# A change to a kernel

A Trainium2 kernel in Tile for eight cores. Each change is traced through the code before it is run; then its result is given, and at the end why.

## The inputs

From the reference program:

~~~python
D_MODEL = 1024
BATCH = 1
SEQ = 1024
DEPTH = 1
N_HEADS = 8
HEAD_DIM = 64
ATTN_WIDTH = N_HEADS * HEAD_DIM
IDX_HEADS = 8
IDX_DIM = 64
TOPK_MAX = 256
Q_BLOCK = 64
POOL_WIDTH = D_MODEL - ATTN_WIDTH
POOL_WINDOWS = (2, 4, 8, 16)
N_POOL_GROUPS = len(POOL_WINDOWS)
POOL_GROUP_DIM = POOL_WIDTH // N_POOL_GROUPS
D_FF = -(-8 * D_MODEL // (3 * 256)) * 256
ROPE_THETA = 10000.0
LN_EPS = 1e-5
ALPHA = (2.0 * DEPTH) ** 0.25
BETA = (8.0 * DEPTH) ** -0.25
N_MOD = 6
IN_SPLITS = (ATTN_WIDTH, ATTN_WIDTH, ATTN_WIDTH, POOL_WIDTH,
             IDX_HEADS * IDX_DIM, IDX_DIM, IDX_HEADS)
W_IN_COLS = sum(IN_SPLITS)
kernel_name = "hymba_dsa_pool_deepnorm_adaln"
_drawn_inputs = setup_float32
def setup_float32(seed: int = 0) -> dict:
    key = jax.random.key(0)
    ks = jax.random.split(key, 16)
    f32 = jnp.float32
    x = jax.random.normal(ks[0], (BATCH, SEQ, D_MODEL), f32)
    c = jax.random.normal(ks[1], (BATCH, D_MODEL), f32)
    w_mod = jax.random.normal(ks[2], (DEPTH, D_MODEL, N_MOD * D_MODEL), f32) * (0.5 * D_MODEL ** -0.5)
    b_mod = 0.02 * jax.random.normal(ks[3], (DEPTH, N_MOD * D_MODEL), f32)
    col_scale = np.concatenate([
        np.full(ATTN_WIDTH, 1.0), np.full(ATTN_WIDTH, 1.0),
        np.full(ATTN_WIDTH, BETA), np.full(POOL_WIDTH, BETA),
        np.full(IDX_HEADS * IDX_DIM, 1.0), np.full(IDX_DIM, 1.0), np.full(IDX_HEADS, 1.0)
    ]).astype(np.float32) * (D_MODEL ** -0.5)
    w_in = jax.random.normal(ks[4], (DEPTH, D_MODEL, W_IN_COLS), f32) * jnp.asarray(col_scale)
    w_pool = jax.random.normal(ks[5], (DEPTH, N_POOL_GROUPS, POOL_GROUP_DIM, POOL_GROUP_DIM), f32) * (POOL_GROUP_DIM ** -0.5)
    pool_scale = 1.0 + 0.1 * jax.random.normal(ks[6], (DEPTH, POOL_WIDTH), f32)
    w_o = jax.random.normal(ks[7], (DEPTH, D_MODEL, D_MODEL), f32) * (BETA * D_MODEL ** -0.5)
    ln1_g = 1.0 + 0.02 * jax.random.normal(ks[8], (DEPTH, D_MODEL), f32)
    ln1_b = 0.02 * jax.random.normal(ks[9], (DEPTH, D_MODEL), f32)
    w_gate = jax.random.normal(ks[10], (DEPTH, D_MODEL, D_FF), f32) * (D_MODEL ** -0.5)
    w_up = jax.random.normal(ks[11], (DEPTH, D_MODEL, D_FF), f32) * (BETA * D_MODEL ** -0.5)
    w_down = jax.random.normal(ks[12], (DEPTH, D_FF, D_MODEL), f32) * (BETA * D_FF ** -0.5)
    ln2_g = 1.0 + 0.02 * jax.random.normal(ks[13], (DEPTH, D_MODEL), f32)
    ln2_b = 0.02 * jax.random.normal(ks[14], (DEPTH, D_MODEL), f32)
    return {"x": x, "c": c, "w_mod": w_mod, "b_mod": b_mod, "w_in": w_in,
            "w_pool": w_pool, "pool_scale": pool_scale, "w_o": w_o,
            "ln1_g": ln1_g, "ln1_b": ln1_b, "w_gate": w_gate, "w_up": w_up,
            "w_down": w_down, "ln2_g": ln2_g, "ln2_b": ln2_b}
def setup_float32(seed=0):
    import zlib
    import numpy as np
    out = dict(_drawn_inputs(seed))
    spreads = {}
    factors = {'b_mod': 8.0,
     'pool_scale': 8.0,
     'ln1_g': 8.841,
     'ln1_b': 8.357,
     'ln2_g': 7.54,
     'ln2_b': 7.87}
    for name, (base, spread) in spreads.items():
        noise = np.random.default_rng([zlib.crc32(name.encode()), seed]).standard_normal(out[name].shape)
        drawn = base * np.exp(spread * noise) if base else spread * noise
        out[name] = __import__('jax').numpy.asarray(drawn.astype(out[name].dtype))
    for name, factor in factors.items():
        out[name] = (out[name] * factor).astype(out[name].dtype)
    return out
def setup_inputs():
    return {k: jnp.asarray(v).astype(jnp.bfloat16) for k, v in setup_float32(0).items()}
~~~

## The kernel

This version passes the check below.

~~~python
import numpy as np
import ml_dtypes
import concourse.bass as bass
from concourse import mybir
from concourse.libnrt import PhysicalAddress, get_dma_mask_from_physical, logical_to_physical_core_id
from concourse.kernels.custom_comms.operand import DstId, remote_transfer
from statistics import NormalDist
from contextlib import ExitStack, contextmanager
BF = mybir.dt.bfloat16
F32 = mybir.dt.float32
I16 = mybir.dt.int16
I32 = mybir.dt.int32
A = mybir.AluOpType
AF = mybir.ActivationFunctionType
AX = mybir.AxisListType
ET = mybir.EngineType
RG = [list(range(8))]
ALPHA = 2.0 ** 0.25
EPS = 1e-5
WINS = (2, 4, 8, 16)
BW = 8192
NIT = 8
def input_shard_spec():
    return {}
def _tables():
    bf = ml_dtypes.bfloat16
    pool = np.zeros((8, 128, 2, 512), np.float32)
    cap = np.zeros((8, 128, 1024), np.float32)
    csT = np.zeros((8, 128, 2, 128), np.float32)
    row = np.zeros((8, 128, 5), np.float32)
    nd = NormalDist()
    inv = 10000.0 ** (-np.arange(0, 64, 2) / 64.0)
    for r in range(8):
        tok = np.array([128 * j + 16 * r + i for j in range(8) for i in range(16)])
        prev = tok - 16
        for g, w in enumerate(WINS):
            for a in range(128):
                t = tok[a]
                cnt = min(t + 1, w)
                d = t - tok
                pool[r, :, 0, g * 128 + a] = ((d >= 0) & (d < w)) / cnt - (d == 0)
                d = t - prev
                pool[r, :, 1, g * 128 + a] = ((d >= 0) & (d < w) & (prev >= 0) & (d <= 16) & (tok // 128 == t // 128)) / cnt
        pool[r, :, 0, :] *= np.tile((tok[:, None] // 128 == tok[None, :] // 128), (1, 4))
        cap[r] = np.where(np.arange(1024)[None, :] <= tok[:, None], 32768.0, -32768.0)
        ang = tok[None, :] * inv[np.arange(128) % 32][:, None]
        csT[r, :, 0, :] = np.cos(ang)
        csT[r, :, 1, :] = np.sin(ang)
        for a, t in enumerate(tok):
            n = t + 1
            row[r, a, 0] = nd.inv_cdf(1 - min(256, 0.995 * n) / n) if n > 256 else 0.0
            row[r, a, 1] = 1.0 if n > 256 else 0.0
            row[r, a, 2] = 0.0 if n > 256 else -32768.0
            row[r, a, 4] = 1.0 / (8000.0 if 256 < n < 266 else 16000.0 if 256 < n < 292 else 32000.0)
            row[r, a, 3] = 0.0 if n > 256 else 2048.0
    rot = np.zeros((128, 128), np.float32)
    for m in range(128):
        b, d = m // 64 * 64, m % 64
        if d < 32:
            rot[b + d + 32, m] = -1.0
        else:
            rot[b + d - 32, m] = 1.0
    ident = np.zeros((128, 2, 128), np.float32)
    ident[:, 0] = np.eye(128)
    ident[:, 1] = rot
    i24 = np.tile(np.arange(1, 25, dtype=np.float32)[None, None], (8, 128, 1))
    return (pool.astype(bf), cap.astype(bf), csT.astype(bf), ident.astype(bf),
            np.concatenate([row, i24], 2).astype(np.float32))
def kernel(tc, ins, outs):
    nc = tc.nc
    t_pool, t_cap, t_cs, t_id, t_row = _tables()
    T_pool = nc.inline_tensor(t_pool, name="t_pool")
    T_cap = nc.inline_tensor(t_cap, name="t_cap")
    T_cs = nc.inline_tensor(t_cs, name="t_cs")
    T_id = nc.inline_tensor(t_id, name="t_id")
    T_row = nc.inline_tensor(t_row, name="t_row")
    x_d = ins["x"][0]
    wmod_d = ins["w_mod"][0].rearrange("(k p) n -> p k n", p=128)
    win_d = ins["w_in"][0].rearrange("(k p) n -> p k n", p=128)
    ld = nc.sync.dma_start
    la = nc.scalar.dma_start
    mm = nc.tensor.matmul
    V, S, G = nc.vector, nc.scalar, nc.gpsimd
    st = ExitStack()
    with st:
        P = st.enter_context(tc.sbuf_pool(name="P", bufs=1))
        ps = st.enter_context(tc.psum_pool(name="ps", bufs=1))
        st.enter_context(tc.manual_schedule(engines={ET.PE, ET.Activation, ET.DVE, ET.Pool, ET.SP}))
        def bank(shape=(128, 512), dt=F32):
            return ps.tile(list(shape), dt, name="mm", tag="mm", bufs=5)
        def w8(name, shape):
            return P.tile(list(shape), BF, name=name, tag="W8", bufs=9)
        def t_(name, shape, dt=BF, **kw):
            return P.tile(list(shape), dt, name=name, **kw)
        cT = t_("cT", [128, 8])
        la(out=cT[:], in_=ins["c"][0].rearrange("(k p) -> p k", p=128))
        ident = t_("ident", [128, 2, 128])
        w_ia = t_("w_ia", [128, 8, 584], tag="wia", bufs=1)
        for k in range(2):
            la(out=w_ia[:, k, :], in_=win_d[:, k, 2048:2632])
        la(out=ident[:], in_=T_id[:, :, :])
        pid = nc.sync.partition_id()
        def wm_tile(n):
            return P.tile([128, 8, 256], BF, name=n, tag="wm", bufs=2)
        brow = t_("brow", [1, 3, 256])
        hb = pid % 2
        goff = pid * 256 + 2048 + (pid // 4) * 2048
        def ld_mod(t, i, off):
            for k in range(0, 8, 2):
                ld(out=t[:, k:k + 2, :], in_=wmod_d[:, k:k + 2, bass.ds(off, 256)])
            ld(out=brow[:, i, :], in_=ins["b_mod"][0:1, bass.ds(off, 256)])
        def ld_win(t, c0, n=512):
            for k in range(8):
                ld(out=t[:, k, :], in_=win_d[:, k, c0:c0 + n])
        wmA = wm_tile("wmA")
        ld_mod(wmA, 0, pid * 256)
        x_own = t_("x_own", [128, 1024])
        xj = x_d.rearrange("(j q) d -> j q d", q=128)
        for k in range(2):
            ld(out=x_own[:, 512 * k:512 * k + 512], in_=xj[:, bass.ds(pid * 16, 16), 512 * k:512 * k + 512])
        cs = t_("cs", [128, 2, 128])
        for k in range(2, 8):
            ld(out=w_ia[:, k, :], in_=win_d[:, k, 2048:2632])
        ld(out=cs[:], in_=T_cs[bass.ds(pid, 1), :, :, :].rearrange("o p a b -> (o p) a b"))
        w_k, w_v, w_q, w_u = [w8(n, (128, 8, 512)) for n in ("w_k", "w_v", "w_q", "w_u")]
        ld_win(w_k, 512)
        rowt = t_("rowt", [128, 29], F32)
        ld(out=rowt[:], in_=T_row[bass.ds(pid, 1), :, :].rearrange("o p a -> (o p) a"))
        cap = t_("cap", [128, 1024], tag="e6", bufs=1)
        wmG = wm_tile("wmG")
        ld_mod(wmG, 1, goff)
        for k in range(2):
            ld(out=cap[:, 512 * k:512 * k + 512], in_=T_cap[bass.ds(pid, 1), :, 512 * k:512 * k + 512].rearrange("o p a -> (o p) a"))
        ld_win(w_q, 0)
        wo = t_("wo", [128, 8, 1024])
        wo_d = ins["w_o"][0].rearrange("(k p) n -> p k n", p=128)
        def ld_wo(ks, by_half):
            for a, b in [(a, b) for a in (range(2) if by_half else ks) for b in (ks if by_half else range(2))]:
                for k, s in (((b, a) if by_half else (a, b)),):
                    ld(out=wo[:, k, 512 * s:512 * s + 512], in_=wo_d[:, k, 512 * s:512 * s + 512])
        x_prev = t_("x_prev", [128, 1024], tag="e2", bufs=1)
        xo = x_d[112:1008, :].rearrange("(j q) d -> j q d", q=128)
        ptab = t_("ptab", [128, 2, 512], tag="e3", bufs=1)
        for k in range(2):
            c = slice(512 * k, 512 * k + 512)
            ld(out=x_prev[0:16, c], in_=x_d[bass.ds(((pid + 7) % 8) * 16, 16), c])
            ld(out=x_prev[16:128, c], in_=xo[:, bass.ds(pid * 16, 16), c])
            ld(out=ptab[:, k, :], in_=T_pool[bass.ds(pid, 1), :, k, :].rearrange("o p b -> (o p) b"))
        ld_win(w_v, 1024)
        wpool = t_("wpool", [128, 4, 128])
        psc = t_("psc", [128, 4])
        gTb = t_("gTb", [128, 2, 8])
        gb = t_("gb", [128, 4, 1024])
        wmB = wm_tile("wmB")
        ld_mod(wmB, 2, pid * 256 + 3072)
        ld(out=psc[:], in_=ins["pool_scale"][0].rearrange("(g d) -> d g", d=128))
        ld_win(w_u, 1536)
        ld(out=wpool[:], in_=ins["w_pool"][0].rearrange("g c d -> c g d"))
        ld_wo((4, 5, 6, 7), True)
        ld_wo((0, 1, 2, 3), False)
        for i, n in enumerate(("ln1_g", "ln1_b")):
            ld(out=gTb[:, i, :], in_=ins[n][0].rearrange("(k p) -> p k", p=128))
        kA = w8("kA", (128, 8, 4, 128))
        hp = w8("hp", (128, 8, 512))
        wgd = ins["w_gate"][0].rearrange("(k p) n -> p k n", p=128)
        wud = ins["w_up"][0].rearrange("(k p) n -> p k n", p=128)
        wdd = ins["w_down"][0].rearrange("(m p) n -> p m n", p=128)
        NT = (4, 4, 3)
        wg, wu, wd = [], [], []
        def ld_ffn():
            for i, n in enumerate(NT):
                wg.append(w8(f"wg{i}", (128, 8, 128 * n)))
                wu.append(w8(f"wu{i}", (128, 8, 128 * n)))
                for t, d in ((wg[i], wgd), (wu[i], wud)):
                    w = 1 if i < 2 else 2
                    for k in range(0, 8, w):
                        ld(out=t[:, k:k + w, :], in_=d[:, k:k + w, bass.ds(hb * 1408 + 512 * i, 128 * n)])
                if i == 0:
                    for e, nm in enumerate(("ln1_g", "ln1_b")):
                        ld(out=gb[:, e, :], in_=ins[nm][0:1, :].broadcast_to([128, 1024]))
            for i, n in enumerate(NT):
                wd.append(w8(f"wd{i}", (128, n, 1024)))
                for m in range(n):
                    ld(out=wd[i][:, m, :], in_=wdd[:, bass.ds(hb * 11 + 4 * i + m, 1), :].rearrange("p o n -> p (o n)"))
            for i, n in enumerate(("ln2_g", "ln2_b")):
                ld(out=gb[:, 2 + i, :], in_=ins[n][0:1, :].broadcast_to([128, 1024]))
        @contextmanager
        def gather(dst, src, pat, **sizes):
            with tc.collective(replica_groups=RG, shared_outs=[dst], sems=1) as cc:
                (rs,) = cc.sems
                n = cc.remote_dma_broadcast_einops(dst, src, remote_sem=rs, repeat=pat, sizes=sizes or None)
                yield
                cc.wait_inc(rs, n, acquire=[dst])
        def allgather(dst, src, pat, **sizes):
            with gather(dst, src, pat, **sizes):
                pass
        konst = t_("konst", [128, 2], F32)
        epst = konst[:, 0:1]
        G.memset(epst, EPS / ALPHA ** 2)
        zw = t_("zw", [128, 512], tag="rl", bufs=4)
        G.memset(zw[:], 0.0)
        hp5 = konst[:, 1:2]
        G.memset(hp5, 0.5)
        good = t_("good", [128, 12])
        gdf = t_("gdf", [128, 12], F32)
        one9 = t_("one9", [128, 1])
        G.memset(one9[:], 1.0)
        one1 = t_("one1", [1, 128])
        G.memset(one1[:], 1.0)
        ridx = t_("ridx", [128, 1024], F32)
        iqZ = t_("iqZ", [128, 8, 128], tag="e1", bufs=1)
        iqB = t_("iqB", [128, 4, 128])
        dgB = t_("dgB", [128, 4, 128])
        for z in (iqZ, iqB, dgB):
            G.memset(z[:], 0.0)
        G.iota(ridx[:], pattern=[[-1, 1024]], base=1024, channel_multiplier=0, allow_small_or_imprecise_dtypes=True)
        pT = P.tile([128, 8, 8, 128], BF, name="pT", tag="big16")
        for j in range(1, 8):
            G.memset(pT[:, j, :, 0:16 * j], 0.0)
        vA = t_("vA", [128, 8, 8, 65])
        vn = t_("vn", [128, 8, 65])
        G.memset(vn[:, :, 64:65], 1.0)
        sc = t_("sc", [128, 3, 8], F32)
        scb = t_("scb", [128, 8])
        S.activation(out=sc[:, 0, :], in_=cT[:], func=AF.Exp, scale=-1.0)
        V.tensor_scalar(out=sc[:, 1, :], in0=sc[:, 0, :], scalar1=1.0, scalar2=None, op0=A.add)
        V.reciprocal(out=sc[:, 2, :], in_=sc[:, 1, :])
        V.tensor_tensor(out=scb[:], in0=sc[:, 2, :], in1=cT[:], op=A.mult)
        scbb = t_("scbb", [128, 8, 128])
        def warm(n):
            pz = bank()
            for _ in range(n):
                mm(pz[:], lhsT=zw[:, 0:128], rhs=zw[:], start=True, stop=True)
        def mod_cols(w, i, dst, ev):
            pm = bank()
            mod_mm(w, i, pm)
            mine = t_(f"mine{i}", [128, 2], F32)
            ev(mine[:], pm[:, 0:2])
            allgather(dst[:], mine[:], "R p f -> S p R f")
        def mod_mm(w, i, pm):
            for c in range(2):
                for k in range(8):
                    mm(pm[:, c:c + 1], lhsT=w[:, k, 128 * c:128 * c + 128], rhs=scb[:, k:k + 1], start=k == 0, stop=False)
                mm(pm[:, c:c + 1], lhsT=brow[:, i, 128 * c:128 * c + 128], rhs=one1[:, 0:1], start=False, stop=True)
        S.copy(scbb[:], scb[:].unsqueeze(2).broadcast_to([128, 8, 128]))
        warm(9)
        modT = t_("modT", [128, 8, 2], F32)
        mod_cols(wmA, 0, modT, V.tensor_copy)
        mT = modT[:].rearrange("p r c -> p (r c)")
        warm(3)
        ptr = [ps.tile([128, 1024], BF, name="ptr", tag="tr"), bank((128, 1024), BF)]
        for a in range(2):
            for k in range(4):
                nc.tensor.transpose(ptr[a][:, 128 * k:128 * k + 128], x_own[:, 512 * a + 128 * k:512 * a + 128 * k + 128], ident[:, 0, :])
        warm(4)
        s1p = t_("s1p", [128, 8], F32)
        V.tensor_scalar(out=s1p[:], in0=mT[:, 8:16], scalar1=1.0, scalar2=None, op0=A.add)
        hT = t_("hT", [128, 8, 128], tag="e5", bufs=1)
        for k in range(4):
            V.tensor_scalar(out=hT[:, k, :], in0=ptr[0][:, 128 * k:128 * k + 128], scalar1=s1p[:, k:k + 1], scalar2=mT[:, k:k + 1], op0=A.mult, op1=A.add)
            S.activation(out=hT[:, 4 + k, :], in_=ptr[1][:, 128 * k:128 * k + 128], func=AF.Identity, scale=s1p[:, 4 + k:5 + k], bias=mT[:, 4 + k:5 + k])
        ikw = t_("ikw", [128, 8, 2, 64], tag="e0", bufs=1)
        for k in range(0, 8, 2):
            V.tensor_copy(ikw[:, k:k + 2, :, :], w_ia[:, k:k + 2, 512:576].unsqueeze(2).broadcast_to([128, 2, 2, 64]))
        def proj(wf, ntile, nm):
            pq = bank()
            for m in range(ntile):
                for k in range(8):
                    mm(pq[:, 128 * m:128 * m + 128], lhsT=wf(k, m), rhs=hT[:, k, :], start=k == 0, stop=k == 7)
            n = 128 * ntile
            raw = t_(nm + "_raw", [128, ntile, 128], tag="raw", bufs=2)
            S.copy(raw[:].rearrange("p m t -> p (m t)"), pq[:, :n])
            return raw
        def rot(raw, ntile):
            pr = bank()
            mm(pr[:, :128 * ntile], lhsT=ident[:, 1, :], rhs=raw[:].rearrange("p m t -> p (m t)"), start=True, stop=True)
            return pr[:, :128 * ntile].rearrange("p (m t) -> p m t", t=128)
        def combine(E, raw, pr, ntile, nm, dst):
            t1 = t_(nm + "_t1", [128, ntile, 128], tag="rt1", bufs=2)
            t2 = t_(nm + "_t2", [128, ntile, 128], tag="rt2", bufs=2)
            E.tensor_tensor(out=t1[:], in0=raw[:], in1=cs[:, 0:1, :].broadcast_to([128, ntile, 128]), op=A.mult)
            E.tensor_tensor(out=t2[:], in0=pr, in1=cs[:, 1:2, :].broadcast_to([128, ntile, 128]), op=A.mult)
            E.tensor_tensor(out=dst[:], in0=t1[:], in1=t2[:], op=A.add)
        cnt = t_("cnt", [128, 9], F32)
        G.memset(cnt[:, 0:1], 2048.0)
        stt = t_("stt", [128, NIT, NIT + 1], F32)
        steps = [BW / 4.0 / 2.0 ** i for i in range(NIT)]
        for i in range(NIT):
            G.memset(stt[:, i, 0:1], -sum(steps[:i + 1]) if i < NIT - 1 else -sum(steps[:i]))
            G.memset(stt[:, :, i + 1], 2.0 * steps[i])
        ikT = t_("ikT", [128, 1, 128])
        ik_raw = proj(lambda k, m: ikw[:, k, :, :].rearrange("p a d -> p (a d)"), 1, "ik")
        pqi2 = [bank((128, 256)) for _ in range(2)]
        def iq_tiles(ms):
            for m in ms:
                for k in range(8):
                    mm(pqi2[m // 2][:, 128 * (m % 2):128 * (m % 2) + 128], lhsT=w_ia[:, k, 128 * m:128 * m + 128], rhs=hT[:, k, :], start=k == 0, stop=k == 7)
        iq_tiles((0,))
        ik_pr = rot(ik_raw, 1)
        combine(V, ik_raw, ik_pr, 1, "ik", ikT)
        ikA = t_("ikA", [128, 8, 128], tag="e7", bufs=1)
        allgather(ikA[:], ikT[:, 0, :], "R p f -> S p R f")
        iq_tiles((1,))
        iq_raw = t_("iq_raw", [128, 4, 128], tag="raw", bufs=2)
        iqv = iqZ[:].rearrange("p (m a) t -> p m a t", a=2)
        def iq_copy(c):
            S.copy(iq_raw[:, 2 * c:2 * c + 2, :].rearrange("p m t -> p (m t)"), pqi2[c][:])
        def iq_finish(c):
            m0 = 2 * c
            pr = bank((128, 256))
            mm(pr[:], lhsT=ident[:, 1, :], rhs=iq_raw[:, m0:m0 + 2, :].rearrange("p m t -> p (m t)"), start=True, stop=True)
            t1 = t_(f"iqt1{c}", [128, 2, 128], tag="rt1", bufs=2)
            t2 = t_(f"iqt2{c}", [128, 2, 128], tag="rt2", bufs=2)
            V.tensor_tensor(out=t1[:], in0=iq_raw[:, m0:m0 + 2, :], in1=cs[:, 0:1, :].broadcast_to([128, 2, 128]), op=A.mult)
            V.tensor_tensor(out=t2[:], in0=pr[:].rearrange("p (m t) -> p m t", t=128), in1=cs[:, 1:2, :].broadcast_to([128, 2, 128]), op=A.mult)
            for a in range(2):
                p = slice(64 * a, 64 * a + 64)
                V.tensor_tensor(out=iqv[p, m0:m0 + 2, a, :], in0=t1[p, :, :], in1=t2[p, :, :], op=A.add)
            for a in range(2):
                p = slice(64 * a, 64 * a + 64)
                S.copy(iqB[p, m0:m0 + 2, 64 * a:64 * a + 64], iqv[p, m0:m0 + 2, a, 64:128])
        pw = bank()
        iw = t_("iw", [128, 8], F32)
        iwL = t_("iwL", [64, 8], F32)
        dg = t_("dg", [128, 8, 128], tag="e4", bufs=1)
        iq_copy(0)
        iq_tiles((2,))
        iq_finish(0)
        iq_tiles((3,))
        iq_copy(1)
        for k in range(8):
            mm(pw[:, 0:8], lhsT=hT[:, k, :], rhs=w_ia[:, k, 576:584], start=k == 0, stop=k == 7)
        for k in range(8):
            mm(pw[0:64, 8:16], lhsT=hT[:, k, 64:128], rhs=w_ia[:, k, 576:584], start=k == 0, stop=k == 7)
        V.tensor_scalar(out=iw[:], in0=pw[:, 0:8], scalar1=1.0 / (8.0 * 8.0 ** 0.5), scalar2=None, op0=A.mult)
        V.tensor_scalar(out=iwL[:], in0=pw[0:64, 8:16], scalar1=1.0 / (8.0 * 8.0 ** 0.5), scalar2=None, op0=A.mult)
        def diag(E, h):
            E.tensor_scalar(out=dg[:, h, :], in0=ident[:, 0, :], scalar1=iw[:, h:h + 1], scalar2=None, op0=A.mult)
        def diagB(E, m):
            E.tensor_scalar(out=dgB[0:64, m, 64:128], in0=ident[0:64, 0, 0:64], scalar1=iwL[:, 2 * m:2 * m + 1], scalar2=None, op0=A.mult)
            E.tensor_scalar(out=dgB[64:128, m, 64:128], in0=ident[64:128, 0, 64:128], scalar1=iw[64:128, 2 * m + 1:2 * m + 2], scalar2=None, op0=A.mult)
        for h in range(3):
            diag(V, h)
        for h in range(3, 8):
            diag(G, h)
        for m in range(4):
            diagB(G, m)
        kT = t_("kT", [128, 4, 128])
        iq_finish(1)
        sc0 = ps.tile([128, 512], F32, name="sc0", tag="big", bufs=2)
        sc1 = ps.tile([128, 512], F32, name="sc1", tag="big", bufs=2)
        ikV = ikA[:].rearrange("p r (j i) -> p j r i", i=16)
        tk = t_("tk", [128, 46], F32)
        c1 = lambda i: tk[:, i:i + 1]
        bst = t_("bst", [128, 8], F32)
        rls = {}
        seq = [(0, h) for h in range(8)] + [(1, m) for m in range(4)]
        def qk(n):
            s, h = seq[n]
            pl = bank()
            mm(pl[:], lhsT=(iqB if s else iqZ)[:, h, :], rhs=ikV[:, 4 * s:4 * s + 4, :, :], start=True, stop=True)
            rl = t_("rl", [128, 512], tag="rl", bufs=4)
            if n % 2 == 0 or n == 11:
                S.activation(out=rl[:], in_=pl[:], func=AF.Relu)
            else:
                V.tensor_scalar(out=rl[:], in0=pl[:], scalar1=0.0, scalar2=None, op0=A.max)
            rls[n] = rl
        def acc(n):
            s, h = seq[n]
            mm((sc1 if s else sc0)[:], lhsT=(dgB if s else dg)[:, h, :], rhs=rls[n][:], start=h == 0, stop=h == (3 if s else 7))
        def gate_rows():
            pg = bank()
            for k in range(8):
                mm(pg[:, 0:256], lhsT=scbb[:, k, :], rhs=wmG[:, k, :], start=k == 0, stop=False)
            mm(pg[:, 0:256], lhsT=one1[:], rhs=brow[:, 1, :], start=False, stop=True)
            S.mul(gm[:], pg[:, 0:256], 1.0 / ALPHA)
        gm = t_("gm", [128, 256])
        gates = t_("gates", [128, 8, 256])
        gv = gates[:].rearrange("p r c -> p (r c)")
        kAr = t_("kAr", [128, 4, 8, 128])
        kV = kA[:].rearrange("p r m (j i) -> p m j r i", i=16)
        qT = t_("qT", [128, 4, 128])
        LAG = 3
        def score_steps(r):
            for n in r:
                qk(n)
                if n >= LAG:
                    acc(n - LAG)
                if n == 2:
                    yield
                if n == 10:
                    V.tensor_reduce(out=c1(0), in_=sc0[:], axis=AX.X, op=A.max, apply_absolute_value=True)
                    V.bn_stats(out=bst[:, 0:6], in_=sc0[:])
                    V.bn_aggr(out=tk[:, 2:4], in_=bst[:, 0:6])
                    V.tensor_scalar(out=c1(0), in0=c1(0), scalar1=1e-30, scalar2=None, op0=A.max)
        for _ in score_steps(range(4)):
            k_raw = proj(lambda k, m: w_k[:, k, 128 * m:128 * m + 128], 4, "k")
        list(score_steps(range(4, 5)))
        k_pr = rot(k_raw, 4)
        k_prs = t_("k_prs", [128, 4, 128], tag="prs", bufs=1)
        S.copy(k_prs[:], k_pr)
        combine(G, k_raw, k_prs[:], 4, "k", kT)
        with gather(kA[:], kT[:], "R p m t -> S p R m t"):
            list(score_steps(range(5, 12)))
            for n in range(12 - LAG, 12):
                acc(n)
            G.tensor_tensor(out=c1(9), in0=c1(3), in1=hp5, op=A.pow)
            q_raw = proj(lambda k, m: w_q[:, k, 128 * m:128 * m + 128], 4, "q")
            gate_rows()
            q_pr = rot(q_raw, 4)
            q_prs = t_("q_prs", [128, 4, 128], tag="prs", bufs=1)
            S.copy(q_prs[:], q_pr)
            V.tensor_reduce(out=c1(1), in_=sc1[:], axis=AX.X, op=A.max, apply_absolute_value=True)
            V.scalar_tensor_tensor(out=c1(5), in0=c1(1), scalar=c1(0), in1=rowt[:, 4:5], op0=A.max, op1=A.mult)
            V.reciprocal(out=c1(6), in_=c1(5))
            u = t_("u", [128, 1024], I16)
            cand = t_("cand", [128, 9], F32)
            gs = t_("gs", [128, 9], F32)
            g16 = t_("g16", [128, 1], I16)
            for a, z in enumerate((sc0, sc1)):
                c = slice(512 * a, 512 * a + 512)
                V.scalar_tensor_tensor(out=u[:, c], in0=z[:], scalar=c1(6), in1=cap[:, c], op0=A.mult, op1=A.min)
            G.tensor_scalar(out=c1(10), in0=c1(9), scalar1=rowt[:, 0:1], scalar2=c1(2), op0=A.mult, op1=A.add)
            G.tensor_scalar(out=c1(11), in0=c1(10), scalar1=c1(6), scalar2=-32000.0 + BW / 2, op0=A.mult, op1=A.max)
            G.tensor_scalar(out=g16[:], in0=c1(11), scalar1=32000.0 - BW / 2, scalar2=None, op0=A.min)
            G.tensor_copy(cand[:, 0:1], g16[:])
            G.tensor_scalar(out=stt[:, :, 0], in0=stt[:, :, 0], scalar1=cand[:, 0:1], scalar2=None, op0=A.add)
            G.tensor_scalar(out=c1(12), in0=cand[:, 0:1], scalar1=-BW / 2, scalar2=rowt[:, 1:2], op0=A.add, op1=A.mult)
            G.tensor_scalar(out=c1(34), in0=c1(12), scalar1=rowt[:, 2:3], scalar2=-1024.0, op0=A.add, op1=A.mult)
            combine(G, q_raw, q_prs[:], 4, "q", qT)
        with gather(gates[:], gm[:], "R p f -> S p R f"):
            ww = t_("ww", [128, 1024], F32, tag="f4", bufs=2)
            S.activation(out=ww[:], in_=u[:], func=AF.Relu, scale=1024.0, bias=c1(34))
            for j in range(8):
                G.tensor_copy(kAr[:, :, j, :].rearrange("p m (r i) -> p m r i", i=16), kV[:, :, j, :, :])
                if j == 2:
                    G.tensor_tensor(out=ww[:], in0=ww[:], in1=ridx[:], op=A.add)
        def expo(j):
            nq = 128 - 16 * j
            for g in range(2):
                pl = bank()
                for hh in range(4):
                    o = 64 * g
                    mm(pl[:, hh * nq:(hh + 1) * nq], lhsT=kAr[o:o + 64, hh, j, :], rhs=qT[o:o + 64, hh, 16 * j:128], start=True, stop=True)
                S.activation(out=pT[:, j, 4 * g:4 * g + 4, 16 * j:128], in_=pl[:, 0:4 * nq].rearrange("p (h t) -> p h t", h=4), func=AF.Exp, scale=0.125)
        def pooled(k):
            pp = bank()
            mm(pp[:], lhsT=x_own[:, 128 * k:128 * k + 128], rhs=ptab[:, 0, :], start=True, stop=False)
            mm(pp[:], lhsT=x_prev[:, 128 * k:128 * k + 128], rhs=ptab[:, 1, :], start=False, stop=True)
            S.activation(out=hp[:, k, :], in_=pp[:], func=AF.Copy, scale=s1p[:, k:k + 1])
        modB = t_("modB", [128, 8, 2], F32)
        mineB = t_("mine2", [128, 2], F32)
        def mod_b():
            pm = bank()
            mod_mm(wmB, 2, pm)
            S.copy(mineB[:], pm[:, 0:2])
        for j in range(8):
            pooled(j)
            if j == 4:
                mod_b()
            if j == 5:
                pv_ = ps.tile([128, 512], F32, name="pv", tag="big", bufs=2)
                for k in range(8):
                    mm(pv_[:], lhsT=hT[:, k, :], rhs=w_v[:, k, :], start=k == 0, stop=k == 7)
        S.copy(vn[:, :, 0:64], pv_[:].rearrange("p (h d) -> p h d", h=8))
        def scale_wo(E, ks):
            for k in ks:
                E.tensor_tensor(out=wo[:, k, :], in0=wo[:, k, :], in1=gv[:, 0:1024], op=A.mult)
        with gather(vA[:].rearrange("p j h d -> p j (h d)"), vn[:].rearrange("p h d -> p (h d)"), "R (j i) c -> S (R i) j c", j=8, i=16):
            pass
        scale_wo(G, (0,))
        with gather(modB[:], mineB[:], "R p f -> S p R f"):
            scale_wo(G, (1,))
        pgc = ps.tile([128, 8, 128], BF, name="pgc", tag="tr")
        for k in range(8):
            nc.tensor.transpose(pgc[:, k, :], gv[:, 128 * k:128 * k + 128], ident[:, 0, :])
        puT = t_("puT", [128, 4, 128], tag="rl", bufs=4)
        pscf = t_("pscf", [128, 4], F32)
        catT = t_("catT", [128, 8, 128], tag="e7", bufs=1)
        mixP = t_("mixP", [128, 8, 128], tag="e5", bufs=1)
        def mix_mm(c, pmx):
            for b in range(4):
                nb_ = 4 * c + b
                for m in (4, 5, 6, 7):
                    mm(pmx[:, 128 * b:128 * b + 128], lhsT=wo[:, m, 128 * nb_:128 * nb_ + 128], rhs=catT[:, m, :], start=m == 4, stop=m == 7)
            return pmx
        def mix_ev(c, pmx):
            for b in range(4):
                nb_ = 4 * c + b
                S.activation(out=mixP[:, nb_, :], in_=pmx[:, 128 * b:128 * b + 128], func=AF.Copy, scale=gcol[:, nb_:nb_ + 1])
        pu = ps.tile([128, 512], F32, name="pu", tag="big", bufs=2)
        def pool_u(gs_):
            for g in gs_:
                for k in range(8):
                    mm(pu[:, 128 * g:128 * g + 128], lhsT=w_u[:, k, 128 * g:128 * g + 128], rhs=hp[:, k, 128 * g:128 * g + 128], start=k == 0, stop=k == 7)
        gcol = t_("gcol", [128, 8], F32)
        expo(0)
        expo(1)
        S.copy(gcol[:], pgc[:, :, 0])
        S.copy(pscf[:], psc[:])
        pool_u((0, 1))
        expo(2)
        pool_u((2, 3))
        S.copy(puT[:].rearrange("p g t -> p (g t)"), pu[:])
        expo(3)
        warm(2)
        po = bank()
        for g in range(4):
            mm(po[:, 128 * g:128 * g + 128], lhsT=wpool[:, g, :], rhs=puT[:, g, :], start=True, stop=True)
        for g in range(4):
            S.activation(out=catT[:, 4 + g, :], in_=po[:, 128 * g:128 * g + 128], func=AF.Copy, scale=pscf[:, g:g + 1])
        junk = t_("junk", [128, 1024], tag="e1", bufs=1)
        for it in range(NIT):
            V.tensor_scalar(out=junk[:], in0=u[:], scalar1=cand[:, it:it + 1], scalar2=0.0, op0=A.is_ge, op1=A.add, accum_out=cnt[:, it + 1:it + 2])
            V.scalar_tensor_tensor(out=gs[:, 0:it + 2], in0=cnt[:, 0:it + 2], scalar=255.5, in1=stt[:, it, 0:it + 2], op0=A.is_ge, op1=A.mult, accum_out=cand[:, it + 1:it + 2])
        hi = cand[:, NIT:NIT + 1]
        V.scalar_tensor_tensor(out=gs[:, 0:NIT], in0=cnt[:, 1:NIT + 1], scalar=255.5, in1=cnt[:, 1:NIT + 1], op0=A.is_lt, op1=A.mult)
        zc = t_("zc", [128, 1024], F32, tag="f4", bufs=2)
        V.scalar_tensor_tensor(out=zc[:], in0=u[:], scalar=hi, in1=ww[:], op0=A.is_lt, op1=A.mult)
        V.tensor_reduce(out=c1(14), in_=gs[:, 0:NIT], axis=AX.X, op=A.max)
        cd = t_("cd", [128, 32], F32, tag="rt1", bufs=2)
        top = t_("top", [128, 24], F32, tag="rt2", bufs=2)
        zq = zc[:].rearrange("p (k f) -> p f k", f=4)
        for f in range(4):
            V.max(out=cd[:, 8 * f:8 * f + 8], in_=zq[:, f, :])
            if f == 0:
                V.tensor_scalar(out=c1(15), in0=c1(14), scalar1=-1.0, scalar2=256.0, op0=A.mult, op1=A.add)
        for f in range(3):
            V.max(out=top[:, 8 * f:8 * f + 8], in_=cd[:])
            if f == 0:
                V.tensor_reduce(out=c1(35), in_=cd[:].rearrange("p (f k) -> p f k", k=8)[:, :, 7], axis=AX.X, op=A.max)
            if f < 2:
                V.match_replace(out=cd[:], in_to_replace=top[:, 8 * f:8 * f + 8], in_values=cd[:], imm_value=0.0)
        V.scalar_tensor_tensor(out=cd[:, 0:24], in0=rowt[:, 5:29], scalar=c1(15), in1=top[:], op0=A.is_equal, op1=A.mult, accum_out=c1(32))
        V.scalar_tensor_tensor(out=c1(33), in0=c1(32), scalar=rowt[:, 1:2], in1=rowt[:, 3:4], op0=A.mult, op1=A.add)
        sel = t_("sel", [128, 1024], tag="e0", bufs=1)
        for a in range(2):
            V.tensor_scalar(out=sel[:, 512 * a:512 * a + 512], in0=ww[:, 512 * a:512 * a + 512], scalar1=c1(33), scalar2=None, op0=A.is_ge)
        ld_ffn()
        pm_ = [ps.tile([128, 512], BF, name="pm_", tag="tr"), bank((128, 512), BF)]
        for a in range(2):
            for j in range(4 * a, 4 * a + 4):
                nc.tensor.transpose(pm_[a][:, 128 * (j % 4):128 * (j % 4) + 128], sel[:, 128 * j:128 * j + 128], ident[:, 0, :])
        mT_ = t_("mT_", [128, 8, 128], tag="e4", bufs=1)
        V.tensor_copy(mT_[:, 0:4, :].rearrange("p j t -> p (j t)"), pm_[0][:])
        S.copy(mT_[:, 4:8, :].rearrange("p j t -> p (j t)"), pm_[1][:])
        expo(4)
        expo(5)
        mix0 = mix_mm(0, ps.tile([128, 512], F32, name="mix0", tag="big", bufs=2))
        expo(6)
        expo(7)
        mix_ev(0, mix0)
        for j in range(8):
            nq = 128 - 16 * j
            V.tensor_tensor(out=pT[:, j, :, 16 * j:128], in0=pT[:, j, :, 16 * j:128], in1=mT_[:, j:j + 1, 16 * j:128].broadcast_to([128, 8, nq]), op=A.mult)
            if j == 0:
                pa = [bank((128, 4, 65)) for _ in range(2)]
            for h in range(8):
                mm(pa[h // 4][:, h % 4, :], lhsT=pT[:, j, 4 * (h % 2) + h // 2, :], rhs=vA[:, j, h, :], start=j == 0 and h % 4 == 0, stop=j == 7 and h % 4 == 3)
            if j == 1:
                mix_ev(1, mix_mm(1, bank()))
        scale_wo(V, (2, 3))
        V.scalar_tensor_tensor(out=c1(36), in0=c1(35), scalar=rowt[:, 1:2], in1=c1(33), op0=A.mult, op1=A.is_le)
        V.scalar_tensor_tensor(out=good[:, 8:9], in0=c1(33), scalar=1025.0, in1=c1(36), op0=A.is_ge, op1=A.mult)
        z1 = [ps.tile([128, 512], F32, name=f"z1{a}", tag="big", bufs=2) for a in range(2)]
        def z1_rest(ss=range(2)):
            for s in ss:
                mm(z1[s][:], lhsT=ident[:, 0, :], rhs=x_own[:, 512 * s:512 * s + 512], start=True, stop=False)
                for b in range(4):
                    mm(z1[s][:, 128 * b:128 * b + 128], lhsT=mixP[:, 4 * s + b, :], rhs=ident[:, 0, :], start=False, stop=False)
        z1_rest((0,))
        rs = t_("rs", [128, 8], F32)
        at = t_("at", [128, 8, 64], tag="rl", bufs=4)
        atf = at[:].rearrange("p h d -> p (h d)")
        pc = [ps.tile([128, 256], BF, name="pc", tag="tr"), bank((128, 256), BF)]
        for g in range(2):
            V.reciprocal(out=rs[:, 4 * g:4 * g + 4], in_=pa[g][:, :, 64])
        for g in range(2):
            V.tensor_tensor(out=at[:, 4 * g:4 * g + 4, :], in0=pa[g][:, :, 0:64], in1=rs[:, 4 * g:4 * g + 4].unsqueeze(2).broadcast_to([128, 4, 64]), op=A.mult)
            for m in (2 * g, 2 * g + 1):
                nc.tensor.transpose(pc[g][:, 128 * (m % 2):128 * (m % 2) + 128], atf[:, 128 * m:128 * m + 128], ident[:, 0, :])
            (V.tensor_copy if g else S.copy)(catT[:, 2 * g:2 * g + 2, :].rearrange("p m t -> p (m t)"), pc[g][:])
        z1_rest((1,))
        G.tensor_scalar(out=gdf[:, 0:8], in0=rs[:], scalar1=1e-30, scalar2=1e25, op0=A.max, op1=A.min)
        G.tensor_tensor(out=gdf[:, 0:8], in0=gdf[:, 0:8], in1=rs[:], op=A.subtract)
        G.tensor_scalar(out=good[:, 0:8], in0=gdf[:, 0:8], scalar1=0.0, scalar2=None, op0=A.is_equal)
        mB = modB[:].rearrange("p r c -> p (r c)")
        gT = t_("gT", [128, 2, 8], F32)
        g2p = t_("g2p", [128, 8], F32)
        b2p = t_("b2p", [128, 8], F32)
        sp2 = t_("sp2", [128, 8], F32)
        G.tensor_copy(gT[:], gTb[:])
        G.tensor_scalar(out=sp2[:], in0=mB[:, 8:16], scalar1=1.0, scalar2=None, op0=A.add)
        G.tensor_tensor(out=g2p[:], in0=gT[:, 0, :], in1=sp2[:], op=A.mult)
        G.tensor_tensor(out=b2p[:], in0=gT[:, 1, :], in1=sp2[:], op=A.mult)
        G.tensor_tensor(out=b2p[:], in0=b2p[:], in1=mB[:, 0:8], op=A.add)
        def project(ms):
            for s in range(2):
                for m in ms:
                    mm(z1[s][:], lhsT=catT[:, m, :], rhs=wo[:, m, 512 * s:512 * s + 512], start=False, stop=m == 3)
        pf = bank()
        mm(pf[0:1, 0:9], lhsT=one9[:], rhs=good[:, 0:9], start=True, stop=True)
        project((0, 1, 2, 3))
        fl = t_("fl", [1, 2], F32)
        fli = t_("fli", [1, 1], I32)
        V.tensor_reduce(out=fl[:, 0:1], in_=pf[0:1, 0:9], axis=AX.X, op=A.add)
        V.tensor_scalar(out=fli[:], in0=fl[:, 0:1], scalar1=128.0 * 9 - 0.5, scalar2=None, op0=A.is_lt)
        class Stats:
            def __init__(self, z, nm):
                self.z = z
                self.bs = t_(nm + "bs", [128, len(z), 6], F32)
                self.mv = t_(nm + "mv", [128, 4], F32)
                self.mu, self.rstd = self.mv[:, 0:1], self.mv[:, 3:4]
            def moments(self):
                for s, t in enumerate(self.z):
                    V.bn_stats(out=self.bs[:, s, :], in_=t)
                V.bn_aggr(out=self.mv[:, 0:2], in_=self.bs[:])
            def root(self):
                S.activation(out=self.mv[:, 2:3], in_=self.mv[:, 1:2], func=AF.Sqrt, bias=epst)
                V.reciprocal(out=self.rstd, in_=self.mv[:, 2:3])
        l1 = Stats([z[:] for z in z1], "l1")
        bad = nc.values_load(fli[0:1, 0:1], min_val=0, max_val=1, engines=[ET.PE, ET.Activation, ET.DVE])
        l1.moments()
        warm(3)
        with tc.If(bad > 0):
            lo, cd, ct, nd = c1(40), c1(41), c1(42), c1(43)
            def bisect(src, need, bits):
                for b in bits:
                    V.tensor_scalar(out=cd, in0=lo, scalar1=2.0 ** b, scalar2=None, op0=A.add)
                    V.tensor_scalar(out=junk[:], in0=src, scalar1=cd, scalar2=0.0, op0=A.is_ge, op1=A.add, accum_out=ct)
                    V.tensor_scalar(out=ct, in0=ct, scalar1=need, scalar2=2.0 ** b, op0=A.is_ge, op1=A.mult)
                    V.tensor_tensor(out=lo, in0=lo, in1=ct, op=A.add)
            V.memset(lo, -32768.0)
            bisect(u[:], 256.0, range(15, -1, -1))
            V.tensor_scalar(out=junk[:], in0=u[:], scalar1=lo, scalar2=0.0, op0=A.is_gt, op1=A.add, accum_out=ct)
            V.tensor_scalar(out=nd, in0=ct, scalar1=-1.0, scalar2=256.0, op0=A.mult, op1=A.add)
            V.tensor_scalar(out=sel[:], in0=u[:], scalar1=lo, scalar2=None, op0=A.is_gt)
            V.scalar_tensor_tensor(out=zc[:], in0=u[:], scalar=lo, in1=ridx[:], op0=A.is_equal, op1=A.mult)
            V.memset(lo, 0.0)
            bisect(zc[:], nd, range(10, -1, -1))
            V.scalar_tensor_tensor(out=sel[:], in0=zc[:], scalar=lo, in1=sel[:], op0=A.is_ge, op1=A.add)
            V.scalar_tensor_tensor(out=sel[:], in0=cap[:], scalar=0.0, in1=sel[:], op0=A.is_gt, op1=A.mult)
            V.tensor_scalar(out=ww[:], in0=sel[:], scalar1=1.0, scalar2=1.0e30, op0=A.subtract, op1=A.mult)
            for h in range(8):
                o = 64 * (h % 2)
                for a in range(2):
                    pl = bank()
                    mm(pl[:], lhsT=qT[o:o + 64, h // 2, :], rhs=kAr[o:o + 64, h // 2, 4 * a:4 * a + 4, :].rearrange("p j t -> p (j t)"), start=True, stop=True)
                    V.tensor_tensor(out=zc[:, 512 * a:512 * a + 512], in0=pl[:], in1=ww[:, 512 * a:512 * a + 512], op=A.add)
                V.tensor_reduce(out=c1(44), in_=zc[:], axis=AX.X, op=A.max)
                V.tensor_scalar(out=c1(45), in0=c1(44), scalar1=-0.125, scalar2=None, op0=A.mult)
                S.activation(out=junk[:], in_=zc[:], func=AF.Exp, scale=0.125, bias=c1(45))
                pj = ps.tile([128, 1024], BF, name="pj", tag="tr")
                for j in range(8):
                    nc.tensor.transpose(pj[:, 128 * j:128 * j + 128], junk[:, 128 * j:128 * j + 128], ident[:, 0, :])
                S.copy(mT_[:].rearrange("p j t -> p (j t)"), pj[:])
                ph = bank((128, 65))
                for j in range(8):
                    mm(ph[:], lhsT=mT_[:, j, :], rhs=vA[:, j, h, :], start=j == 0, stop=j == 7)
                V.reciprocal(out=rs[:, h:h + 1], in_=ph[:, 64:65])
                V.tensor_scalar(out=at[:, h, :], in0=ph[:, 0:64], scalar1=rs[:, h:h + 1], scalar2=None, op0=A.mult)
            pj = ps.tile([128, 1024], BF, name="pj", tag="tr")
            for m in range(4):
                nc.tensor.transpose(pj[:, 128 * m:128 * m + 128], atf[:, 128 * m:128 * m + 128], ident[:, 0, :])
            S.copy(catT[:, 0:4, :].rearrange("p m t -> p (m t)"), pj[:, 0:512])
            z1_rest()
            project((0, 1, 2, 3))
            l1.moments()
        warm(3)
        S.activation(out=pscf[:, 0:1], in_=hp5, func=AF.Sqrt)
        l1.root()
        mu, rstd = l1.mu, l1.rstd
        nb = t_("nb", [128, 1], F32)
        V.scalar_tensor_tensor(out=nb[:], in0=mu, scalar=-1.0, in1=rstd, op0=A.mult, op1=A.mult)
        n1 = [t_(f"n1_{q}", [128, 256]) for q in range(4)]
        h2T = t_("h2T", [128, 8, 128], tag="e3", bufs=1)
        for q in range(2):
            c = slice(256 * q, 256 * q + 256)
            S.activation(out=n1[2 + q][:], in_=z1[1][:, c], func=AF.Identity, bias=nb[:], scale=rstd)
            V.tensor_scalar(out=n1[q][:], in0=z1[0][:, c], scalar1=mu, scalar2=rstd, op0=A.subtract, op1=A.mult)
        pn = [ps.tile([128, 256], BF, name="pn", tag="tr")] + [bank((128, 256), BF) for _ in range(3)]
        p7 = bank((128, 128), BF)
        for q in (0, 2, 1, 3):
            for e in range(2):
                nc.tensor.transpose(p7[:] if (q, e) == (3, 1) else pn[q][:, 128 * e:128 * e + 128], n1[q][:, 128 * e:128 * e + 128], ident[:, 0, :])
        for k in (0, 4, 1, 5, 2, 6, 3, 7):
            src = p7[:] if k == 7 else pn[k // 2][:, 128 * (k % 2):128 * (k % 2) + 128]
            if 3 < k < 7:
                S.activation(out=h2T[:, k, :], in_=src, func=AF.Identity, scale=g2p[:, k:k + 1], bias=b2p[:, k:k + 1])
            else:
                V.tensor_scalar(out=h2T[:, k, :], in0=src, scalar1=g2p[:, k:k + 1], scalar2=b2p[:, k:k + 1], op0=A.mult, op1=A.add)
        S.activation(out=pscf[:, 0:1], in_=hp5, func=AF.Silu)
        h2P = t_("h2P", [128, 8, 128], tag="e5", bufs=1)
        part_t = t_("part", [128, 2, 512], tag="e1", bufs=1)
        part = [part_t[:, a, :] for a in range(2)]
        al = P.tile([128, 4, 8, 256], BF, name="al", tag="big16")
        r1f = t_("r1f", [128, 1024], F32, tag="f4", bufs=2)
        r1 = t_("r1", [128, 1024], tag="e6", bufs=1)
        def route(arm, q):
            me = arm.logical
            base = me - me % 8
            src = arm.pa.phys
            dst = logical_to_physical_core_id(base + q, arm.node_id_4, trn_type="TRN2")
            m = get_dma_mask_from_physical(src, dst) if src != dst else 0xffff
            l = [e for e in range(16) if m >> e & 1][:8]
            assert len(l) == 8
            p = PhysicalAddress.from_phys(dst)
            return DstId(rid=p.rid, pnc=p.pnc), sum(1 << e for e in l)
        with tc.collective(replica_groups=RG, shared_outs=[h2P[:], part_t[:], al[:]], sems=8) as cc:
            hand = cc.remote_sem_update_broadcast(cc.sems[7]).ins
            def to_peer(src, dst, sem):
                for arm in tc.SwitchCoreId([ET.Pool]):
                    d, mask = route(arm, (arm.logical % 8) ^ 1)
                    cc.remote_dma_fused([remote_transfer(dst_ids=[d], dma_engine_mask=mask, remote_sem=sem.sem, src=src, dst=dst)])
            to_peer(h2T[:], h2P[:], cc.sems[0])
            hids = t_("hids", [128, 2, 11, 128], tag="wia", bufs=1)
            def gate_up(who, i):
                h2 = (h2T, h2P)[who]
                hid = hids[:, who, :, :]
                n = NT[i]
                pgt = bank()
                put = bank()
                if who == 0 and i == 0:
                    for k in (0, 4, 1, 5, 2, 6, 3, 7):
                        for m in range(n):
                            mm(pgt[:, 128 * m:128 * m + 128], lhsT=wg[i][:, k, 128 * m:128 * m + 128], rhs=h2[:, k, :], start=k == 0 and m == 0, stop=k == 7 and m == n - 1)
                else:
                    for m in range(n):
                        for k in range(8):
                            mm(pgt[:, 128 * m:128 * m + 128], lhsT=wg[i][:, k, 128 * m:128 * m + 128], rhs=h2[:, k, :], start=k == 0, stop=k == 7)
                for m in range(n):
                    for k in range(8):
                        mm(put[:, 128 * m:128 * m + 128], lhsT=wu[i][:, k, 128 * m:128 * m + 128], rhs=h2[:, k, :], start=k == 0, stop=k == 7)
                sg = t_("sg", [128, 512], tag="raw", bufs=2)
                S.activation(out=sg[:, 0:128 * n], in_=pgt[:, 0:128 * n], func=AF.Silu)
                V.tensor_tensor(out=hid[:, 4 * i:4 * i + n, :].rearrange("p m t -> p (m t)"), in0=put[:, 0:128 * n], in1=sg[:, 0:128 * n], op=A.mult)
                if who == 0 and i == 0:
                    for s in range(2):
                        c = slice(512 * s, 512 * s + 512)
                        V.scalar_tensor_tensor(out=r1f[:, c], in0=z1[s][:], scalar=mu, in1=gb[:, 0, c], op0=A.subtract, op1=A.mult)
                        V.scalar_tensor_tensor(out=r1f[:, c], in0=r1f[:, c], scalar=rstd, in1=gb[:, 1, c], op0=A.mult, op1=A.add)
                for d in {(0, 1): (0,), (1, 1): (1,), (1, 2): (2,)}.get((who, i), ()):
                    V.tensor_tensor(out=wd[d][:], in0=wd[d][:], in1=gv[:, 1024:2048].unsqueeze(1).broadcast_to([128, NT[d], 1024]), op=A.mult)
            for who, i in ((0, 0), (1, 0), (0, 1), (1, 1), (1, 2), (0, 2)):
                if (who, i) == (1, 0):
                    cc.wait_inc(cc.sems[0], 8, acquire=[h2P[:]])
                gate_up(who, i)
            S.activation(out=pscf[:, 0:1], in_=hp5, func=AF.Sqrt)
            hid0, hid1 = hids[:, 0, :, :], hids[:, 1, :, :]
            for s in range(2):
                pp = bank()
                for m in range(11):
                    mm(pp[:], lhsT=hid1[:, m, :], rhs=wd[m // 4][:, m % 4, 512 * s:512 * s + 512], start=m == 0, stop=m == 10)
                mypart = t_(f"mypart{s}", [128, 512], tag="rl", bufs=4)
                S.copy(mypart[:], pp[:])
                to_peer(mypart[:], part[s], cc.sems[1 if s == 0 else 6])
            z2 = [ps.tile([128, 512], F32, name=f"z2{a}", tag="big", bufs=2) for a in range(2)]
            z2[1] = z2[1][:, 0:256]
            z2 = [z2[0][:], z2[1], bank((128, 256))[:]]
            zq2 = [z2[0][:, 0:256], z2[0][:, 256:512], z2[1], z2[2]]
            for s in range(2):
                cc.wait_inc(cc.sems[1 if s == 0 else 6], 8, acquire=[part[s]])
                c = slice(512 * s, 512 * s + 512)
                V.tensor_tensor(out=r1[:, c], in0=r1f[:, c], in1=part[s], op=A.add)
            for z, o in zip(z2, (0, 512, 768)):
                c = slice(o, o + z.shape[1])
                for m in range(11):
                    mm(z, lhsT=hid0[:, m, :], rhs=wd[m // 4][:, m % 4, c], start=m == 0, stop=False)
                mm(z, lhsT=ident[:, 0, :], rhs=r1[:, c], start=False, stop=True)
            l2 = Stats(z2, "l2")
            l2.moments()
            l2.root()
            mu2, rstd2 = l2.mu, l2.rstd
            y1 = t_("ytmp", [128, 1024], F32, tag="f4", bufs=2)
            y = [t_(f"y{q}", [128, 256], tag="rl", bufs=4) for q in range(4)]
            for q in range(4):
                c = slice(256 * q, 256 * q + 256)
                V.scalar_tensor_tensor(out=y1[:, c], in0=zq2[q], scalar=mu2, in1=gb[:, 2, c], op0=A.subtract, op1=A.mult)
                V.scalar_tensor_tensor(out=y[q][:], in0=y1[:, c], scalar=rstd2, in1=gb[:, 3, c], op0=A.mult, op1=A.add)
            od = outs[0][0].rearrange("(j p) d -> p j d", p=128)
            oj = outs[0][0].rearrange("(j p) d -> j p d", p=128)
            for arm in tc.SwitchCoreId([ET.Pool, ET.SP]):
                d, mask = route(arm, 0)
                rr = 16 * (arm.logical % 8)
                def arrived(q):
                    cc.wait_inc(cc.sems[2 + q], 56, acquire=[al[:, q, :, :]])
                    ld(out=od[16:128, :, 256 * q:256 * q + 256], in_=al[16:128, q, :, :])
                for q in range(4):
                    if rr == 0:
                        ld(out=oj[:, 0:16, 256 * q:256 * q + 256], in_=y[q][:])
                        if q > 0:
                            arrived(q - 1)
                    else:
                        cc.remote_dma_fused([remote_transfer(dst_ids=[d], dma_engine_mask=1 << e, remote_sem=cc.sems[2 + q].sem, src=y[q][16 * j:16 * j + 16, :], dst=al[rr:rr + 16, q, j, :])
                                             for j, e in enumerate(x for x in range(16) if mask >> x & 1)])
                if rr == 0:
                    arrived(3)
            cc.wait_inc(cc.sems[7], hand.remote_sem_inc(), acquire=[al[:]])
~~~

## The check

Each version is built for the chip and then run in the instruction-level simulator with its race detector on. The run must end, and the outputs must be finite and agree with the reference within bounds. A version can fail by a data race, a semaphore race, a deadlock, NaN or inf, wrong values, a read of memory that it has not written, or a refusal by the build. The simulator fills memory that was never written with NaN and refuses most reads of bytes that still belong to an earlier tile. Tile gives a tile its slot at its first write; tiles of one tag take their slots in the order in which the code first writes them, while other ready work may be reordered; a deadlock over slots is found when the kernel is built.

## Change 1, to the kernel above

~~~diff
--- before.py
+++ after.py
@@ -507,8 +507,6 @@
         po = bank()
         for g in range(4):
             mm(po[:, 128 * g:128 * g + 128], lhsT=wpool[:, g, :], rhs=puT[:, g, :], start=True, stop=True)
-        for g in range(4):
-            S.activation(out=catT[:, 4 + g, :], in_=po[:, 128 * g:128 * g + 128], func=AF.Copy, scale=pscf[:, g:g + 1])
         junk = t_("junk", [128, 1024], tag="e1", bufs=1)
         for it in range(NIT):
             V.tensor_scalar(out=junk[:], in0=u[:], scalar1=cand[:, it:it + 1], scalar2=0.0, op0=A.is_ge, op1=A.add, accum_out=cnt[:, it + 1:it + 2])
@@ -536,6 +534,7 @@
         sel = t_("sel", [128, 1024], tag="e0", bufs=1)
         for a in range(2):
             V.tensor_scalar(out=sel[:, 512 * a:512 * a + 512], in0=ww[:, 512 * a:512 * a + 512], scalar1=c1(33), scalar2=None, op0=A.is_ge)
+        V.tensor_tensor(out=catT[:, 4:8, :], in0=po[:].rearrange("p (g t) -> p g t", t=128), in1=pscf[:].unsqueeze(2).broadcast_to([128, 4, 128]), op=A.mult)
         ld_ffn()
         pm_ = [ps.tile([128, 512], BF, name="pm_", tag="tr"), bank((128, 512), BF)]
         for a in range(2):
@@ -543,8 +542,8 @@
                 nc.tensor.transpose(pm_[a][:, 128 * (j % 4):128 * (j % 4) + 128], sel[:, 128 * j:128 * j + 128], ident[:, 0, :])
         mT_ = t_("mT_", [128, 8, 128], tag="e4", bufs=1)
         V.tensor_copy(mT_[:, 0:4, :].rearrange("p j t -> p (j t)"), pm_[0][:])
+        expo(4)
         S.copy(mT_[:, 4:8, :].rearrange("p j t -> p (j t)"), pm_[1][:])
-        expo(4)
         expo(5)
         mix0 = mix_mm(0, ps.tile([128, 512], F32, name="mix0", tag="big", bufs=2))
         expo(6)
@@ -557,11 +556,12 @@
                 pa = [bank((128, 4, 65)) for _ in range(2)]
             for h in range(8):
                 mm(pa[h // 4][:, h % 4, :], lhsT=pT[:, j, 4 * (h % 2) + h // 2, :], rhs=vA[:, j, h, :], start=j == 0 and h % 4 == 0, stop=j == 7 and h % 4 == 3)
+            if j == 2:
+                V.scalar_tensor_tensor(out=c1(36), in0=c1(35), scalar=rowt[:, 1:2], in1=c1(33), op0=A.mult, op1=A.is_le)
+                V.scalar_tensor_tensor(out=good[:, 8:9], in0=c1(33), scalar=1025.0, in1=c1(36), op0=A.is_ge, op1=A.mult)
             if j == 1:
                 mix_ev(1, mix_mm(1, bank()))
         scale_wo(V, (2, 3))
-        V.scalar_tensor_tensor(out=c1(36), in0=c1(35), scalar=rowt[:, 1:2], in1=c1(33), op0=A.mult, op1=A.is_le)
-        V.scalar_tensor_tensor(out=good[:, 8:9], in0=c1(33), scalar=1025.0, in1=c1(36), op0=A.is_ge, op1=A.mult)
         z1 = [ps.tile([128, 512], F32, name=f"z1{a}", tag="big", bufs=2) for a in range(2)]
         def z1_rest(ss=range(2)):
             for s in ss:
~~~

### Trace

1. Hunks, in order.
- Hunk 1 drops four ScalarE `S.activation` writes of `catT[:, 4 + g, :]`, which read `po` (tag "mm", 5 banks) and `pscf`.
- Hunk 2 adds one VectorE `tensor_tensor` after `sel`, reading the same `po` and `pscf` and writing `catT[:, 4:8, :]` (tag e7).
- Hunk 3 puts `expo(4)` ahead of the ScalarE copy out of `pm_[1]`.
- Hunk 4 moves the two VectorE writes of `c1(36)` and `good[:, 8:9]` into the j loop, at j == 2.

2. Is the new operand set legal? `po[:].rearrange("p (g t) -> p g t", t=128)` is [128, 4, 128] fp32 in PSUM. `pscf[:].unsqueeze(2).broadcast_to([128, 4, 128])` is fp32 in SBUF with a zero step on the last dimension. The output is [128, 4, 128] bf16 in SBUF. The Trainium skill's PSUM page allows a VectorE instruction one tensor input from PSUM, and only `po` lies there. The narrow-write rule concerns PSUM outputs, and this output is SBUF. All operands start at partition 0, so the quadrant hazard is absent.

3. Are the values equal? Before, for g = 0, columns 0..127 of `po` times `pscf[:, 0:1]` went to block 4; for g = 3, columns 384..511 times `pscf[:, 3:4]` went to block 7. The broadcast gives group g the same column g, and output block 4+g. Both multiply in fp32 and round once to bf16.

4. Who writes `pscf` and `po` first? `S.copy(pscf[:], psc[:])` precedes `pool_u((0, 1))` in the code. `po` gets four matmuls with `start=True, stop=True`, covering all 512 columns. Could `pscf` be spoiled before the later read? Its next writer is `S.activation(out=pscf[:, 0:1], in_=hp5, func=AF.Sqrt)`, after the If. It comes later in the trace, so Tile's tracked write-after-read edge holds it behind the VectorE read.

5. `catT` takes e7 after `ikA`. Its first write is now on VectorE. The readers of `ikA` are the `qk` matmuls through `ikV`, all traced before; the slot's release depends on them. Those matmuls feed `sc0` and `sc1`, from which `u` is made, and VectorE reads `u` before `sel`, so they are long finished. The readers of blocks 4..7 are in `mix_mm(0, ...)` and `mix_mm(1, bank())`, both after the new write. Blocks 0..3 are written after the loop, as before.

6. Does the longer life of `po` starve the five banks? First writes after it run `pm_[1]`, expo(4) g=0, expo(4) g=1, expo(5) g=0, expo(5) g=1. The first four sit beside `po` and make five; the sixth needs one of them. `po` is freed by the new VectorE instruction, which needs `sel` done and the `po` matmuls; neither depends on anything later on TensorE. Besides, the `pm_` transposes read `sel`. The chain that makes `sel` needs `u`, `ww`, `cand` and `rowt`, all made from earlier work. No cycle arises.

7. Hunk 3: ScalarE now runs two Exp, then `S.copy(mT_[:, 4:8, :]...)`. The Exp instructions wait for expo(4) matmuls, which stand on TensorE behind the transposes. Those read `kAr` and `qT`, not `mT_`. Does expo(4) need `pm_[1]` to be freed? At most `po`, `pm_[1]` and its two banks are live, four of five. `pT[:, 4, ...]` is multiplied by the mask only later, in the loop, so Exp still writes it first. `mT_` blocks 4..7 are first read at j = 4, with the dependence on the copy traced before it.

8. Could two engines meet in one bank? VectorE reads `po` while TensorE may write `pm_[1]`, a different live tile; the language rule is that live tiles never share a bank. "mm" 5, "tr" 1 and "big" 2 make 8 banks, unchanged.

9. Hunk 4: at j = 0 and j = 1 nothing moves; at j = 2, `c1(36)` is formed from `c1(35)`, `rowt` and `c1(33)`; at j = 7 nothing. `c1(35)` is written after the first `V.max(out=top...)`, and `c1(33)` before `sel`; both precede the loop. Nothing rewrites them between the new and old places. The pair is a VectorE read-after-write through `c1(36)`, ordered by Tile's semaphores as at the old place. `good[:, 8:9]` is read by the `pf` matmul, still later.

10. Removed waits: the four activations carried only waits on `po`, `pscf` and the e7 slot, and the new instruction takes those over. No collective semaphore is touched. The riskiest new access is the late read of `po`; the fact closing it is that `sel` and the `po` matmuls never wait for a later bank. The forecast is that the version passes.

Verdict before the run: it passes the check (chance of passing: 95 in 100).

### Result

The version passed the check.

## Why change 1 passed

A near version read memory that it had not written, or went out of bounds:

~~~text
concourse.bass_interp.WorkerFailure: Worker process crashed during simulation: 1 (exit code 1), 2 (exit code 1), 3 (exit code 1), 4 (exit code 1), 5 (exit code 1), 6 (exit code 1), 7 (exit code 1), 8 (exit code 1)
Worker 1 raised RuntimeError: Attempt to read data for sbuf tensor tk_468 (id: 67) accessed memory that's uninitialized
(The other workers' errors are in this exception's `raised`, and on stderr.)
~~~

From that version to this one:

~~~diff
--- before.py
+++ after.py
@@ -472,6 +472,4 @@
         with gather(modB[:], mineB[:], "R p f -> S p R f"):
             scale_wo(G, (1,))
-        V.scalar_tensor_tensor(out=c1(36), in0=c1(35), scalar=rowt[:, 1:2], in1=c1(33), op0=A.mult, op1=A.is_le)
-        V.scalar_tensor_tensor(out=good[:, 8:9], in0=c1(33), scalar=1025.0, in1=c1(36), op0=A.is_ge, op1=A.mult)
         pgc = ps.tile([128, 8, 128], BF, name="pgc", tag="tr")
         for k in range(8):
@@ -559,4 +557,7 @@
             for h in range(8):
                 mm(pa[h // 4][:, h % 4, :], lhsT=pT[:, j, 4 * (h % 2) + h // 2, :], rhs=vA[:, j, h, :], start=j == 0 and h % 4 == 0, stop=j == 7 and h % 4 == 3)
+            if j == 2:
+                V.scalar_tensor_tensor(out=c1(36), in0=c1(35), scalar=rowt[:, 1:2], in1=c1(33), op0=A.mult, op1=A.is_le)
+                V.scalar_tensor_tensor(out=good[:, 8:9], in0=c1(33), scalar=1025.0, in1=c1(36), op0=A.is_ge, op1=A.mult)
             if j == 1:
                 mix_ev(1, mix_mm(1, bank()))
~~~

The version holds because the two moved VectorE instructions read only columns of `tk` that are already filled. `c1(35)` is written by the `V.tensor_reduce` under `if f == 0:` in the `top` loop. `c1(33)` is written just before `sel`. Both stand above the pT loop, so at `if j == 2:` both columns exist; `good[:, 8:9]` is still written before the `pf` matmul reads it.

The near version put the same two lines after `scale_wo(G, (1,))`, before `pgc`. That is ahead of the bisection, the `V.max` calls and both producers. Its message, a read of uninitialized memory in `tk_468`, fits: nothing had written columns 33 and 35. The message names the tensor but not the column or instruction. The place of the pair is all that differs between the failing version and the passing one, so the read is the pair's.

The deciding rule, from the code and the message: an instruction reads what earlier lines have written, and dependency tracking cannot order a read behind a writer that comes later in the code.

The change's other risk, `po` held until VectorE reads it, closes because that instruction stands behind `sel` on VectorE and otherwise needs only `pscf`, the four `po` matmuls and the e7 slot that `ikA` leaves. No later bank is involved.

The trace in hindsight. The forecast was right. Step 9 decided it: it located the writes of `c1(35)` and `c1(33)` and set both before the loop, the fact the near version breaks. 

Step 10 ranked the late `po` read as riskiest; the neighbouring failure came through `tk` instead, which step 9 had already closed. Step 6's count agrees: `po`, `pm_[1]`, two banks of `expo(4)` and one of `expo(5)` fill five, and the sixth needs one of them freed.

The simulator pass settles the doubts about bank starvation, e7 reuse and the ScalarE order around `expo(4)` for the checker. The chip was not run.

To carry over. When a change moves an instruction that reads scratch columns, find the line that writes each column and check that it stands above the new place, since columns of one tile such as `tk` are filled at widely separate points.
